# A change to a kernel

A Trainium2 kernel in raw Bass. Each change is traced through the code before it is run; then its result is given, and at the end why.

## The inputs

From the reference program:

~~~python
D_MODEL = 1024
BATCH = 1
SEQ = 1024
DEPTH = 1
DEC_BATCH = 8
DEC_SEQ = 1
PAST_LEN = 8192
PAGE_SIZE = 128
N_MEM = 256
D_MIX = D_MODEL
D_CONV = D_MIX // 2
D_GLA = D_MIX - D_CONV
CONV_W = 31
GLA_HEADS = 4
GLA_DK = D_GLA // 2 // GLA_HEADS
GLA_DV = D_GLA // GLA_HEADS
GLA_RANK = 16
GLA_TAU = 16.0
GLA_CHUNK = 16
XA_HEADS = 4
XA_HD = D_MODEL // XA_HEADS
D_FF = 4 * D_MODEL
EPS = 1e-6
D_IN = 2 * D_CONV + 2 * GLA_HEADS * GLA_DK + GLA_HEADS * GLA_DV + D_GLA + GLA_RANK
kernel_name = 'hybrid_conformer_gla_xattn_decoder_step'
_drawn_inputs = setup_inputs
def setup_inputs(seed: int = 0) -> dict:
    key = jax.random.key(seed)
    ks = jax.random.split(key, 32)
    f32 = jnp.float32
    def nrm(k, shape, scale):
        return scale * jax.random.normal(k, shape, f32)
    return {
        'x_prompt': nrm(ks[0], (BATCH, SEQ, D_MODEL), 1.0),
        'x_sample': nrm(ks[1], (DEC_BATCH, DEC_SEQ, D_MODEL), 1.0),
        'cache_conv': nrm(ks[2], (DEPTH, DEC_BATCH, CONV_W - 1, D_CONV), 0.5),
        'state_gla': nrm(ks[3], (DEPTH, DEC_BATCH, GLA_HEADS, GLA_DK, GLA_DV), 1.0),
        'cache_mem_k': nrm(ks[4], (DEPTH, DEC_BATCH, N_MEM, XA_HEADS, XA_HD), 1.0),
        'cache_mem_v': nrm(ks[5], (DEPTH, DEC_BATCH, N_MEM, XA_HEADS, XA_HD), 1.0),
        'mem_prompt': nrm(ks[6], (BATCH, N_MEM, D_MODEL), 1.0),
        'norm_mix_g': 1.0 + nrm(ks[7], (DEPTH, D_MODEL), 0.02),
        'w_in': nrm(ks[8], (DEPTH, D_MODEL, D_IN), D_MODEL ** -0.5),
        'w_alpha': nrm(ks[9], (DEPTH, GLA_RANK, GLA_HEADS * GLA_DK), GLA_RANK ** -0.5),
        'b_alpha': nrm(ks[10], (DEPTH, GLA_HEADS * GLA_DK), 0.1),
        'w_dw': nrm(ks[11], (DEPTH, CONV_W, D_CONV), CONV_W ** -0.5),
        'b_dw': nrm(ks[12], (DEPTH, D_CONV), 0.02),
        'conv_ln_g': 1.0 + nrm(ks[13], (DEPTH, D_CONV), 0.02),
        'conv_ln_b': nrm(ks[14], (DEPTH, D_CONV), 0.02),
        'gla_norm_g': 1.0 + nrm(ks[15], (DEPTH, GLA_DV), 0.02),
        'w_out': nrm(ks[16], (DEPTH, D_MIX, D_MODEL), D_MIX ** -0.5),
        'norm_xa_g': 1.0 + nrm(ks[17], (DEPTH, D_MODEL), 0.02),
        'mem_norm_g': 1.0 + nrm(ks[18], (DEPTH, D_MODEL), 0.02),
        'w_xq': nrm(ks[19], (DEPTH, D_MODEL, D_MODEL), D_MODEL ** -0.5),
        'w_xk': nrm(ks[20], (DEPTH, D_MODEL, D_MODEL), D_MODEL ** -0.5),
        'w_xv': nrm(ks[21], (DEPTH, D_MODEL, D_MODEL), D_MODEL ** -0.5),
        'w_xo': nrm(ks[22], (DEPTH, D_MODEL, D_MODEL), D_MODEL ** -0.5),
        'norm_ffn_g': 1.0 + nrm(ks[23], (DEPTH, D_MODEL), 0.02),
        'w_up': nrm(ks[24], (DEPTH, D_MODEL, D_FF), D_MODEL ** -0.5),
        'w_down': nrm(ks[25], (DEPTH, D_FF, D_MODEL), D_FF ** -0.5),
        'final_g': 1.0 + nrm(ks[26], (D_MODEL,), 0.02),
    }
def setup_inputs(seed=0):
    import zlib
    import numpy as np
    out = dict(_drawn_inputs(seed))
    spreads = {}
    factors = {'b_dw': 3.599,
     'conv_ln_g': 5.849,
     'conv_ln_b': 7.665,
     'gla_norm_g': 6.857,
     'norm_xa_g': 8.0,
     'mem_norm_g': 2.897,
     'norm_ffn_g': 3.363,
     'final_g': 2.745}
    for name, (base, spread) in spreads.items():
        noise = np.random.default_rng([zlib.crc32(name.encode()), seed]).standard_normal(out[name].shape)
        drawn = base * np.exp(spread * noise) if base else spread * noise
        out[name] = __import__('jax').numpy.asarray(drawn.astype(out[name].dtype))
    for name, factor in factors.items():
        out[name] = (out[name] * factor).astype(out[name].dtype)
    return out
~~~

## The kernel

This version passes the check below. Parts that the changes do not touch are left out, as marked.

~~~python
from contextlib import ExitStack
import concourse.bass as bass
from concourse import mybir
F32 = mybir.dt.float32
F32R = mybir.dt.float32r
I8 = mybir.dt.int8
ALU = mybir.AluOpType
ACT = mybir.ActivationFunctionType
AX = mybir.AxisListType.X
P = 128
D = 1024
KT = D // P
SEQ = 1024
NS = 8
T = NS + SEQ
NB = 3
CB = T // NB
MEM = 256
EPS = 1e-6
DC = 512
CT = DC // P
CW = 31
H = 4
DK = 64
DV = 128
RANK = 16
TAU = 16.0
C = 128
NC_ = SEQ // C
HD = 256
FG = 4
T_KV = 0
T_IN = 16
N_IN = 21
I_A, I_K, I_Q, I_V, I_R = 8, 9, 11, 13, 17
T_OUT = T_IN + N_IN
# ... lines 37 to 41 left out
N_TAPS = CT * CW
ORDER = [("kv", n) for n in range(4)]
for _i in range(12):
    ORDER += [("in", _i), ("kv", 4 + _i)]
ORDER += [("in", _i) for _i in range(12, N_IN)]
# ... lines 47 to 61 stand in the diff
MISC = {name: n for n, name in enumerate(name for p in sorted(AFTER) for name in AFTER[p])}
TAPS_DVE = [(m, w) for m in (0, 2, 3) for w in range(CW)]
TAPS_POOL = [(1, w) for w in range(CW)]
def taps_after(p):
    def upto(q):
        first, last = PLACE["in", 1] + 1, PLACE["in", 12]
# ... lines 68 to 74 left out
P_BDW, P_LNG, P_LNB, P_GLAG, P_BAL = 40, 44, 48, 52, 53
P_WDW = 55
NPAR = P_WDW + CT * CW
def build(nc, a, o):
    names = ExitStack()
    with names:
        base = (nc.sbuf_base + 31) // 32 * 32
        def at(name, offset, shape, dt=F32):
            return nc.alloc_sbuf_tensor_at(name, shape, dt, offset=base + offset)
        def sem(name):
            return names.enter_context(nc.semaphore(name))
        SPLIT = KT * 2 * T * 4
        a_op = at("a_op", 0, [P, KT, 2, T], F32R)
        o1 = SPLIT
        w_split = at("w_split", o1, [P, 2, 2, KT, P], F32R)
        o1 += 2 * 2 * KT * P * 4
        w_raw = at("w_raw", o1, [P, 2, KT, P])
# ... lines 92 to 98 left out
        tmp = at("tmp", o1, [P, 2, T])
# ... lines 100 to 102 left out
        ones = at("ones", o1 + 512, [P, P])
        par = at("par", o1 + 1024, [P, NPAR])
# ... lines 105 to 107 left out
        walpha = at("walpha", o2, [RANK, 2 * P])
        o2 += 1024
        small = at("small", o2, [P, 192])
# ... lines 111 to 118 left out
        o_q = o_y + CT * T * 4
# ... lines 120 to 125 left out
        conv_smp = at("conv_smp", o_cs, [P, CT, NS, CW])
        conv_y = at("conv_y", o_y, [P, CT, T])
        q_t = at("q_t", o_q, [P, 2, T])
        k_t = at("k_t", o_k, [P, 2, T])
        la = at("la", o_z, [P, 2, T])
        v_tok = at("v_tok", o_v, [P, NC_, DC])
        r_t = at("r_t", o_r, [P, H, T])
# ... lines 133 to 135 left out
        x_in = at("x_in", o_y, [P, KT, T])
# ... lines 137 to 141 left out
        msq = at("msq", o_z, [P, KT, MEM])
        sc_t = at("sc_t", o_u, [P, 2, NC_, 2, C])
# ... lines 144 to 150 stand in the diff
        kv = at("kv", ox, [P, 2, 2, 4, MEM], F32R)
        pt = at("pt", ox + 16384, [P, 2, 2, 512], F32R)
        ex = at("ex", ox + 24576, [P, NC_, MEM])
        qzs = at("qzs", o1, [P, KT, 320])
        pz = at("pz", o1 + KT * 320 * 4, [P, 2, H, 80])
        o_cache = o1 + KT * 320 * 4 + 2560
        NCS = 6
# ... lines 158 to 160 left out
        PS = [names.enter_context(nc.psum_tensor(f"ps{i}", [P, NB, 512], F32)) for i in range(2)]
        M = [names.enter_context(nc.psum_tensor(f"m{i}", [P, 512], F32)) for i in range(2)]
        x_part = [sem(f"x_part{i}") for i in range(4)]
# ... lines 164 to 167 left out
        conv_st, conv_lo, gla_lo = sem("conv_st"), sem("conv_lo"), sem("gla_lo")
        zero_s, qzero = sem("zero_s"), sem("qzero")
        goo_s = sem("goo_s")
        vsp, vb_in, smp_s = sem("vsp"), sem("vb_in"), sem("smp_s")
        kx_s2, xr = sem("kx_s2"), [sem("xr0"), sem("xr1")]
        par_in, x_in_s, wa_in, cs_in, st_in = (sem(n) for n in ("par_in", "x_in_s", "wa_in", "cs_in", "st_in"))
        consts, eps_s = sem("consts"), sem("eps_s")
        w_in = [sem("w_in0"), sem("w_in1")]
        w_hi, w_lo = sem("w_hi"), sem("w_lo")
        tile_done = sem("tile_done")
        ps_free = sem("ps_free")
        op_hi, op_lo = sem("op_hi"), sem("op_lo")
# ... lines 180 to 186 left out
        sig_s, u_s, silu_s = sem("sig_s"), sem("u_s"), sem("silu_s")
# ... lines 188 to 190 left out
        yn_s = sem("yn_s")
        lsub_s, lexp_s, lev_s, pp_s, sel_s = (sem(n) for n in ("lsub_s", "lexp_s", "lev_s", "pp_s", "sel_s"))
        qk_in_s, kx_s, qi_s, kt_s, ktr_s, kvp_s, dec_s, st_s, go_s, gor_s = (sem(n) for n in (
            "qk_in_s", "kx_s", "qi_s", "kt_s", "ktr_s", "kvp_s", "dec_s", "st_s", "go_s", "gor_s"))
        ks_s, ksr_s, vb_s, ov_s, stn_s, os_s, osr_s, sdec_s = (sem(n) for n in (
            "ks_s", "ksr_s", "vb_s", "ov_s", "stn_s", "os_s", "osr_s", "sdec_s"))
        gsq_s, gn_s, gnr_s, grs_s, gm_s = (sem(n) for n in ("gsq_s", "gn_s", "gnr_s", "grs_s", "gm_s"))
# ... lines 198 to 207 left out
        def cols(ap):
            return ap.rearrange("p (b c) -> p b c", b=NB)
        def pcols(i):
            return PS[i][:, :, 0:CB]
        def prompt(t2):
            return t2[:, :, NS:T]
        def o_cols(h):
            return small[:, 160:192].rearrange("p (a s b) -> p a s b", a=2, b=2)[:, h // 2, :, h % 2]
        NR = NC_ // 2
# ... lines 217 to 222 left out
        def wait_read(eng, name):
            _, b, n = misc(name)
            eng.wait_ge(misc_free[b], n + 1)
        def unit(u):
# ... lines 227 to 234 left out
        v_spill = nc.dram_tensor("v_spill", (NS, DC), F32, kind="Internal").ap()
        x_spill = nc.dram_tensor("x_spill", (P, KT, T), F32, kind="Internal").ap()
        block = names.enter_context(nc.Block())
        @block.sync
        def _(sp):
            sp.dma_start(m_raw[:, 0:4, :], a["mem"][:, 0:4, :]).then_inc(m_part[0], 16)
# ... lines 241 to 247 stand in the diff
            sp.dma_start(m_raw[:, 4:8, :], a["mem"][:, 4:8, :]).then_inc(m_part[1], 16)
            load_w(1, 1, False)
            for t in range(2, T_XO + 2):
                load_w(t, t % 2)
                for q in range(4):
                    if t == PLACE["kv", 2 * q + 1] + 4:
                        sp.wait_ge(ps_free, PLACE["kv", 2 * q + 1] + 1)
# ... lines 255 to 313 left out
        def _(gp):
            n = 0
            def link(ins):
                nonlocal n
                n += 1
                ins.then_inc(link_g, 1)
                gp.wait_ge(link_g, n)
# ... lines 321 to 329 left out
            for l, s in enumerate(LEVELS):
# ... lines 331 to 333 left out
                link(gp.affine_select(out=odd, in_=odd, compare_op=ALU.is_ge, fill=0.0,
                                      base=0, pattern=[[-2 * s, nb], [0, s]], channel_multiplier=1))
                link(gp.affine_select(out=odd, in_=odd, compare_op=ALU.is_ge, fill=0.0,
                                      base=s if s == 1 else s - 1, pattern=[[2 * s, nb], [0, s]], channel_multiplier=-1))
            link(gp.memset(keep[:, :], 1))
# ... lines 339 to 346 stand in the diff
                ee, eo = even_odd(tmp[:, pair, 0:SEQ], s)
                if u == 2:
                    gp.wait_ge(yn_s, CT)
                if u >= 4:
                    wait_full(gp, ("unit", u - 2, 1))
                if s == 1:
                    gp.tensor_tensor(ee, bo, be, ALU.subtract).then_inc(lsub_s, 1)
                    gp.memset(eo, 0.0).then_inc(lsub_s, 1)
# ... lines 355 to 360 left out
            for p in range(T_OUT):
                lo(p + 2, p % 2)
                for j in range(*taps_after(p)[1]):
                    m, w = TAPS_POOL[j]
                    gp.wait_ge(prod_s, j + 1)
                    if w == 0:
                        gp.engine_nop().then_inc(pool_tap, 1)
# ... lines 368 to 378 stand in the diff
                    if u >= 2 and u + 2 < N_UNITS:
                        level_sub(u + 2)
            for m in range(CT):
                gp.wait_ge(op_hi, 16 + m + 1)
                gp.tensor_tensor(a_op[:, m, 1, :], conv_y[:, m, :], a_op[:, m, 0, :].bitcast(F32), ALU.subtract).then_inc(conv_lo, 1)
            gp.wait_ge(dec_s, 2)
            gp.wait_ge(smp_s, 1)
            gp.wait_ge(vb_in, 64)
# ... lines 387 to 391 left out
            for pair in range(2):
                db = small[:, 16 + pair * NS:16 + (pair + 1) * NS].unsqueeze(2).broadcast_to([P, NS, DV])
                s3 = st_smp[:, pair, :].rearrange("p (s v) -> p s v", s=NS)
# ... lines 395 to 405 left out
        def _(act):
            n = 0
            def link(ins):
                nonlocal n
                n += 1
                ins.then_inc(link_a, 1)
                act.wait_ge(link_a, n)
            def w_high(t, slot, count=None):
                if isinstance(t, int) and t >= N_T:
                    return
                act.wait_ge(w_in[slot], ((t // 2) if isinstance(t, int) else count) * 16 + 16)
                if not isinstance(t, int) or t >= 2:
                    act.wait_ge(tile_done, t - 1)
                act.activation(w_split[:, slot, 0, :, :], w_raw[:, slot, :, :], ACT.Copy).then_inc(w_hi, 1)
            def norm(k, n_sums, width=None):
                blocks = [(b * CB, CB) for b in range(NB)] if width is None else [(0, width)]
                for j, (c0, w) in enumerate(blocks):
                    act.wait_ge(sum_s, n_sums + j + 1)
                    act.activation(rstd[:, c0:c0 + w], M[j % 2][:, 0:w], ACT.Ln, bias=small[:, 128:129],
                                   scale=1.0 / D).then_inc(sumr_s, 1)
# ... lines 426 to 442 stand in the diff
            w_high(1, 1)
            act.wait_ge(eps_s, 1)
            act.wait_ge(sum_s, 1)
            act.activation(m_rstd[:, :], M[0][:, 0:MEM], ACT.Ln, bias=small[:, 128:129], scale=1.0 / D).then_inc(sumr_s, 1)
            act.wait_ge(sumr_s, 1)
            act.activation(m_rstd[:, :], m_rstd[:, :], ACT.Exp, scale=-0.5).then_inc(rstd_s, 1)
            def square(src, dst_first, j, n0):
                if j == 0:
                    act.activation(acc[:, :], src, ACT.Square).then_inc(sq_s, 1)
                else:
                    if j >= 3:
                        act.wait_ge(acc_s, n0 + j - 1)
                    act.activation(tmp[:, j % 2, :], src, ACT.Square).then_inc(sq_s, 1)
            for k in range(KT):
                if k % 2 == 0:
# ... lines 458 to 466 stand in the diff
            def read(name, src, dst, **kw):
                bank, b, _ = misc(name)
                wait_full(act, name)
# ... lines 470 to 480 stand in the diff
                    m, w = TAPS_POOL[j]
                    tap = par[:, P_WDW + m * CW + w:P_WDW + m * CW + w + 1]
# ... lines 483 to 487 left out
                    if w == 0:
                        act.activation(conv_y[:, m, NS:T], conv_in[:, m, w:w + SEQ], ACT.Identity,
                                       bias=par[:, P_BDW + m:P_BDW + m + 1], scale=tap).then_inc(prod_s, 1)
# ... lines 491 to 501 left out
                for name in AFTER.get(p, ()):
# ... lines 503 to 514 left out
                    if name[0] == "mean":
                        j = name[1]
                        read(name, lambda b: b[:, 0:CB], tmp[:, 0, j * CB:(j + 1) * CB], scale=1.0 / DC)
                        if j == NB - 1:
                            for m in range(CT):
# ... lines 520 to 522 left out
                                dst = acc[:, :] if m == 0 else tmp[:, 1, :]
                                act.activation(dst, conv_y[:, m, :], ACT.Square).then_inc(lsq_s, 1)
                    if name[0] == "var":
# ... lines 526 to 528 left out
                        act.activation(tmp[:, 0, j * CB:(j + 1) * CB], bank[:, 0:CB], ACT.Ln,
                                       bias=small[:, 128:129], scale=1.0 / DC).then_inc(misc_free[b], 1)
                        if j == NB - 1:
                            wait_read(act, ("var", 1))
                            wait_read(act, ("var", 2))
                            act.activation(tmp[:, 0, :], tmp[:, 0, :], ACT.Exp, scale=-0.5).then_inc(lnr_s, 1)
                            level_exp(2)
                            level_exp(3)
                for u in UNITS_AFTER.get(p, ()):
# ... lines 538 to 555 stand in the diff
                act.activation(a_op[:, m, 0, :], conv_y[:, m, :], ACT.Copy).then_inc(op_hi, 1)
            for g in range(4):
                act.wait_ge(qi_s, 1)
                read(("kt", g), lambda b: b[:, :].rearrange("p (c a n) -> p c a n", c=2, a=2), k_in[:, 2 * g:2 * g + 2, :, :])
            for r in range(NR):
# ... lines 561 to 582 stand in the diff
                act.wait_ge(ps_free, t + 1)
                if gain is not None:
                    act.activation(b_op[:, m, 0, :], x_res[:, m, :], ACT.Copy,
                                   scale=par[:, gain + m:gain + m + 1]).then_inc(op_hi, 1)
                square(x_res[:, m, :], None, m, n_sq)
# ... lines 588 to 664 left out
                act.dma_start(o["y"][:, m, :], x_res[:, m, :]).then_inc(out_s, 16)
# ... lines 666 to 683 stand in the diff
            def no_wait(k):
                return None
            def sums(need, n_sums, width=None):
                pe.wait_ge(acc_s, need)
                for j, (c0, w) in enumerate(ALL if width is None else [(0, width)]):
# ... lines 689 to 696 left out
            def mv_turn(g):
                def ops(bank):
                    for j in range(2):
                        for mt in range(2):
                            last = pe.transpose(bank[:, (2 * mt + j) * P:(2 * mt + j + 1) * P],
# ... lines 702 to 742 left out
            for p in range(T_OUT):
# ... lines 744 to 755 left out
                for name in AFTER.get(p, ()):
# ... lines 757 to 768 left out
                    if name[0] == "var":
                        pe.wait_ge(lacc_s, CT)
                        channel_sum(*name)
                    if name[0] == "unit":
                        unit_scores(*name[1:])
# ... lines 774 to 781 stand in the diff
                    pe.wait_ge(st_s, 4 * (c - 1))
                for pair in range(2):
# ... lines 784 to 801 stand in the diff
                        last = pe.matmul(dst, v_tok[:, c, h * DV:(h + 1) * DV], sc_t[:, pair, c, par_, :], start=True, stop=(c == 0))
                        if c >= 1:
# ... lines 804 to 809 stand in the diff
                for pair in range(2):
                    for s in range(NS):
                        j = pair * NS + s
                        last = pe.matmul(bank[:, 2 * j:2 * j + 2], st_smp[:, pair, s * DV:(s + 1) * DV],
# ... lines 814 to 834 stand in the diff
                    tile_product(t, t % 2, b_op, ALL, wait_lo(16) if t == T_XQ else no_wait)
# ... lines 836 to 838 left out
            for h in range(H):
# ... lines 840 to 930 left out
        def _(dve):
            n = 0
            def link(ins):
                nonlocal n
                n += 1
                ins.then_inc(link_v, 1)
                dve.wait_ge(link_v, n)
            dve.memset(small[:, 128:129], EPS).then_inc(eps_s, 1)
            def low(dst, src, gain, hi, sem_, need):
                dve.wait_ge(sem_, need)
                if gain is None:
                    return dve.tensor_tensor(dst, src, hi.bitcast(F32), ALU.subtract)
                return dve.scalar_tensor_tensor(out=dst, in0=src, scalar=gain, in1=hi.bitcast(F32),
                                                op0=ALU.mult, op1=ALU.subtract)
# ... lines 945 to 949 left out
            def kv_evac(n):
                p = PLACE["kv", n]
                dve.wait_ge(tile_done, p + 1)
                if n == 0:
                    dve.wait_ge(rstd_s, 1)
                g = n // 2
                if n < 8:
                    dst = m_out[:, g % 2, n % 2, :]
                    if g >= 2 and n % 2 == 0:
                        dve.wait_ge(kvst, 16 * (g - 1))
                else:
                    dst = mvt[:, g % 2, n % 2, :]
                    if g >= 6 and n % 2 == 0:
                        wait_full(dve, ("mv", g - 6))
                dve.tensor_tensor(dst, PS[p % 2][:, 0, 0:MEM], m_rstd[:, :], ALU.mult).then_inc(ps_free, 1)
# ... lines 965 to 978 stand in the diff
                src = conv_in[:, m, w:w + SEQ]
                t_ = par[:, P_WDW + m * CW + w:P_WDW + m * CW + w + 1]
                if w == 0:
                    link(dve.tensor_scalar(dst, src, t_, par[:, P_BDW + m:P_BDW + m + 1], ALU.mult, ALU.add))
                else:
                    link(dve.scalar_tensor_tensor(out=dst, in0=src, scalar=t_, in1=dst, op0=ALU.mult, op1=ALU.add))
            def level_mul(u):
# ... lines 986 to 996 left out
                for par_ in range(2):
                    rows = slice(DK * par_, DK * (par_ + 1))
                    s_ = max(s, 1)
                    dst = qz[u % 2][rows, :].rearrange("p (c a n s) -> p c a n s", c=NC_, a=2, s=s_)[:, :, par_, :, :]
# ... lines 1001 to 1006 left out
            def level_select(u, g):
# ... lines 1008 to 1010 left out
                wait_full(dve, ("unit", u, g))
                dst = sc_t[:, pair, 4 * g:4 * g + 4, :, :].rearrange("p c a (n e s) -> p (c a) n e s", e=2, s=s_)
                e = 0 if l == 0 else 1
                mk = even_odd(mask[:, l, :], s_)[e].unsqueeze(1).broadcast_to([P, 8, C // (2 * s_), s_])
# ... lines 1015 to 1020 stand in the diff
                    dve.wait_ge(tile_done, p + 1)
                    if i == 0:
                        dve.wait_ge(rstd_s, 2)
                        link(dve.memset(conv_in[:, :, 0:CW - 1], 0.0))
# ... lines 1025 to 1045 left out
                    elif i < I_R:
# ... lines 1047 to 1053 left out
                        dve.tensor_tensor(cols(r_t[:, 2 + m % 2, :]), ps, cols(rstd[:, :]), ALU.mult).then_inc(ps_free, 1)
                    else:
                        if i == I_R:
                            dve.wait_ge(pool_tap, CW)
                        if i >= I_R + 2:
                            wait_full(dve, ("v", 3, 2))
# ... lines 1060 to 1065 stand in the diff
                        bank, bk, _ = misc(("z", j))
                        wait_full(dve, ("z", j))
                        dve.tensor_scalar(la[:, pair, b * CB:(b + 1) * CB], bank[:, 0:CB],
                                          par[:, P_BAL + pair:P_BAL + pair + 1], None, ALU.add).then_inc(misc_free[bk], 1)
                if kind == "in" and i == I_Q:
# ... lines 1071 to 1076 left out
                if kind == "in" and i == I_V:
                    link(dve.tensor_copy(small[:, 64:80].rearrange("p (a s) -> p a s", a=2), k_t[:, :, 0:NS]))
                    link(dve.memset(small[:, 80:112], 0.0))
                    for par_ in range(2):
                        rows = slice(DK * par_, DK * (par_ + 1))
                        dst = small[rows, 80:112].rearrange("p (a s b) -> p a s b", a=2, b=2)[:, :, :, par_]
# ... lines 1083 to 1100 stand in the diff
                        dve.tensor_tensor(conv_y[:, m, :], conv_y[:, m, :], tmp[:, 0, :], ALU.subtract).then_inc(mean_s, 1)
                    for m in range(CT):
                        dve.wait_ge(lsq_s, m + 1)
                        if m == 0:
                            dve.engine_nop().then_inc(lacc_s, 1)
# ... lines 1106 to 1112 stand in the diff
                    dve.wait_ge(conv_st, 32)
                    for u in range(2):
                        link(dve.memset(qz[u][:, :], 0.0) if u else dve.memset(qz[0], 0.0))
                    level_mul(0)
                for u in UNITS_AFTER.get(p, ()):
# ... lines 1118 to 1120 left out
                    if u + 1 < N_UNITS and u != 0:
                        level_mul(u + 1)
# ... lines 1123 to 1138 stand in the diff
                    kvp = PS[0][p0:p0 + DK, c % 2, h * DV:(h + 1) * DV]
                    if c == 0:
                        dve.tensor_copy(state[p0:p0 + DK, 0, pair, :], kvp).then_inc(st_s, 1)
                    else:
                        if h == 0:
                            dve.wait_ge(st_s, H * c)
                            dve.wait_ge(dec_s, 1)
# ... lines 1146 to 1170 stand in the diff
                if gain is not None:
                    low(b_op[:, m, 1, :], x_res[:, m, :], par[:, gain + m:gain + m + 1], b_op[:, m, 0, :],
                        op_hi, n_op + m + 1).then_inc(op_lo, 1)
# ... lines 1174 to 1282 left out
def kernel(x_prompt, x_sample, cache_conv, state_gla, cache_mem_k, cache_mem_v, mem_prompt, norm_mix_g, w_in,
# ... lines 1284 to 1309 left out
    par = np.concatenate([feat(mem_norm_g[0]), feat(norm_mix_g[0]), feat(norm_xa_g[0]), feat(norm_ffn_g[0]),
                          feat(final_g), feat(b_dw[0]), feat(conv_ln_g[0]), feat(conv_ln_b[0]),
                          feat(gla_norm_g[0]), feat(b_alpha[0]), wdw], axis=1)
# ... lines 1313 to 1329 left out
    ins = {k: nc.dram_tensor(f"in_{k}", v.shape, F32, kind="ExternalInput").ap() for k, v in arrays.items()}
# ... lines 1331 to 1342 left out
~~~

## The check

Each version is built for the chip and then run in the instruction-level simulator with its race detector on. The run must end, and the outputs must be finite and agree with the reference within bounds. A version can fail by a data race, a semaphore race, a deadlock, NaN or inf, wrong values, a read of memory that it has not written, or a refusal by the build. The simulator fills memory that was never written with NaN and refuses most reads of bytes that still belong to an earlier tile.

## Change 1, to the kernel above

~~~diff
--- before.py
+++ after.py
@@ -47,15 +47,16 @@
 PLACE = {what: t for t, what in enumerate(ORDER)}
 assert len(ORDER) == T_OUT
 N_UNITS = 2 * (len(LEVELS) + 1)
-UNITS_AFTER = {PLACE["in", 17]: range(0, 3), PLACE["in", 18]: range(3, 7), PLACE["in", 19]: range(7, N_UNITS)}
+UNITS_AFTER = {PLACE["in", 16]: range(0, 3), PLACE["in", 17]: range(3, 7), PLACE["in", 18]: range(7, 11),
+               PLACE["in", 19]: range(11, N_UNITS)}
 AFTER = {}
 for _g in range(4):
     AFTER.setdefault(PLACE["kv", 9 + 2 * _g] + 1, []).append(("mv", _g))
 AFTER.setdefault(PLACE["in", I_K], []).extend(("z", j) for j in range(2 * NB))
 for _m in range(4):
     AFTER.setdefault(PLACE["in", I_V + _m + 1], []).extend(("v", _m, g) for g in range(3))
-AFTER[PLACE["in", I_V + 2]].extend(("mean", b) for b in range(NB))
-AFTER[PLACE["in", I_V + 3]].extend(("var", b) for b in range(NB))
+AFTER[PLACE["in", I_V + 1]].extend(("mean", b) for b in range(NB))
+AFTER[PLACE["in", I_V + 2]].extend(("var", b) for b in range(NB))
 for _p, _us in UNITS_AFTER.items():
     AFTER.setdefault(_p, []).extend(("unit", u, g) for u in _us for g in range(2))
 AFTER[T_OUT - 1] = [("kt", g) for g in range(4)] + [("smp", 0)]
@@ -144,7 +145,8 @@
         qz = [acc[:, 0:SEQ], at("qz1", o_cs, [P, SEQ])]
         k_in = at("k_in", o_k, [P, NC_, 2, P])
         state = at("state", o_z, [P, NC_, 2, DV])
-        sq_t = at("sq_t", o_q, [P, H, T])
+        sq_t = at("sq_t", (KT - 2) * 2 * T * 4, [P, H, T])
+        lnv = at("lnv", o_q, [P, H, T])
         st_smp = tmp[:, :, 0:SEQ]
         vb = [acc[:, 0:NS * DV], at("vb1", o_cs, [P, NS * DV])]
         ox = o1 + SPLIT
@@ -241,7 +243,7 @@
             sp.dma_start(par[:, :], a["par"]).then_inc(par_in, 16)
             def load_w(t, slot, wait=True):
                 if wait:
-                    sp.wait_ge(w_lo, t - 1)
+                    sp.wait_ge(w_lo, t * 2 - 2)
                 src = WT[t] if isinstance(t, int) else WT[bass.ds(t, 1)].rearrange("a p k n -> (a p) k n")
                 sp.dma_start(w_raw[:, slot, :, :], src).then_inc(w_in[slot], 16)
             load_w(0, 0, False)
@@ -339,8 +341,10 @@
             gp.memset(keep[:, :].rearrange("p (c n) -> p c n", n=C)[:, :, 0:1], 0).then_inc(consts, 1)
             def lo(t, slot):
                 gp.wait_ge(w_hi, t + 1)
-                gp.tensor_tensor(w_split[:, slot, 1, :, :], w_raw[:, slot, :, :],
-                                 w_split[:, slot, 0, :, :].bitcast(F32), ALU.subtract).then_inc(w_lo, 1)
+                for k in (0, KT // 2):
+                    part = slice(k, k + KT // 2)
+                    gp.tensor_tensor(w_split[:, slot, 1, part, :], w_raw[:, slot, part, :],
+                                     w_split[:, slot, 0, part, :].bitcast(F32), ALU.subtract).then_inc(w_lo, 1)
             def level_sub(u):
                 l, pair, s = unit(u)
                 be, bo = even_odd(la[:, pair, NS:T], s)
@@ -368,11 +372,11 @@
                     else:
                         gp.wait_ge(pool_tap, j)
                         gp.tensor_tensor(conv_y[:, m, NS:T], conv_y[:, m, NS:T], prod[:, j % 2, 0:SEQ], ALU.add).then_inc(pool_tap, 1)
-                if p == PLACE["in", I_V + 1]:
+                if p == PLACE["in", I_V]:
                     gp.wait_ge(dve_tap, 1)
                     gp.wait_ge(conv_st, 32)
                     gp.memset(sc_t[:, :, :, :, :], 0.0).then_inc(zero_s, 1)
-                if p == PLACE["in", I_V + 3]:
+                if p == PLACE["in", I_V + 2]:
                     level_sub(2)
                     level_sub(3)
                 for u in UNITS_AFTER.get(p, ()):
@@ -426,17 +430,19 @@
                 act.wait_ge(sumr_s, n_sums + len(blocks))
                 w = blocks[-1][0] + blocks[-1][1]
                 act.activation(rstd[:, 0:w], rstd[:, 0:w], ACT.Exp, scale=-0.5).then_inc(rstd_s, 1)
-            act.dma_start(x_in[:, 0:2, :], a["x"][:, 0:2, :]).then_inc(x_part[0], 16)
-            for i in range(1, 4):
+            def load_x(i):
                 act.dma_start(x_in[:, 2 * i:2 * i + 2, :], a["x"][:, 2 * i:2 * i + 2, :]).then_inc(x_part[i], 16)
-            act.dma_start(walpha[:, :], a["w_alpha"]).then_inc(wa_in, 16)
-            act.dma_start(conv_smp[:, :, :, :], a["conv_cache"]).then_inc(cs_in, 16)
             act.wait_ge(par_in, 16)
+            load_x(0)
             for k in range(KT):
                 if k % 4 == 0:
                     act.wait_ge(m_part[k // 4], 16)
                 if k == 4:
                     w_high(0, 0)
+                    for i in range(1, 4):
+                        load_x(i)
+                    act.dma_start(walpha[:, :], a["w_alpha"]).then_inc(wa_in, 16)
+                    act.dma_start(conv_smp[:, :, :, :], a["conv_cache"]).then_inc(cs_in, 16)
                 act.activation(m_op[:, k, 0, :], m_raw[:, k, :], ACT.Copy,
                                scale=par[:, G_MEM + k:G_MEM + k + 1]).then_inc(op_hi, 1)
             act.activation(msq[:, :, :], m_raw[:, :, :], ACT.Square).then_inc(sq_s, 1)
@@ -458,9 +464,10 @@
                     act.wait_ge(x_part[k // 2], 16)
                 act.activation(a_op[:, k, 0, :], x_in[:, k, :], ACT.Copy,
                                scale=par[:, G_MIX + k:G_MIX + k + 1]).then_inc(op_hi, 1)
-                square(x_in[:, k, :], None, k, 1)
                 if k % 2 == 1:
                     w_high(2 + k // 2, (k // 2) % 2)
+            for k in range(KT):
+                square(x_in[:, k, :], None, k, 1)
             def level_exp(u):
                 act.wait_ge(lsub_s, 2 * (u - 1))
                 act.activation(tmp[:, u % 2, 0:SEQ], tmp[:, u % 2, 0:SEQ], ACT.Exp, scale=1.0 / TAU).then_inc(lexp_s, 1)
@@ -470,11 +477,21 @@
                 act.activation(dst, src(bank), ACT.Copy, **kw).then_inc(misc_free[b], 1)
             for p in range(T_OUT):
                 kind, i = ORDER[p]
+                if p == T_OUT - 1:
+                    act.wait_ge(kx_s, 1)
+                    act.activation(tmp[:, :, 0:SEQ], tmp[:, :, 0:SEQ], ACT.Exp, scale=1.0 / TAU).then_inc(kx_s2, 1)
+                    last = prompt(la).rearrange("p a (c n) -> p a c n", n=C)[:, :, :, C - 1]
+                    act.activation(small[:, 0:16].rearrange("p (a c) -> p a c", a=2), last, ACT.Exp,
+                                   scale=1.0 / TAU).then_inc(dec_s, 1)
+                    act.activation(small[:, 16:32].rearrange("p (a s) -> p a s", a=2), la[:, :, 0:NS], ACT.Exp,
+                                   scale=1.0 / TAU).then_inc(dec_s, 1)
+                    act.wait_ge(dec_s, 2)
+                    act.activation(prompt(la), prompt(la), ACT.Exp, scale=1.0 / TAU).then_inc(kx_s2, 1)
                 if p >= 4:
+                    w_high(p + 2, p % 2)
                     if kind == "in" and i < 8 and i % 2 == 1:
                         act.wait_ge(ps_free, p + 1)
                         act.activation(tmp[:, 1, :], tmp[:, 1, :], ACT.Sigmoid).then_inc(sig_s, 1)
-                    w_high(p + 2, p % 2)
                     if p == 4:
                         norm(1, 1)
                 for j in range(*taps_after(p)[1]):
@@ -538,18 +555,10 @@
                     if u >= 2 and u + 2 < N_UNITS:
                         level_exp(u + 2)
                 if p == PLACE["in", I_R]:
+                    act.wait_ge(yn_s, CT)
                     for m in range(CT):
                         act.activation(conv_y[:, m, :], conv_y[:, m, :], ACT.Silu, bias=par[:, P_LNB + m:P_LNB + m + 1],
                                        scale=par[:, P_LNG + m:P_LNG + m + 1]).then_inc(ysil_s, 1)
-            act.wait_ge(kx_s, 1)
-            act.activation(tmp[:, :, 0:SEQ], tmp[:, :, 0:SEQ], ACT.Exp, scale=1.0 / TAU).then_inc(kx_s2, 1)
-            last = prompt(la).rearrange("p a (c n) -> p a c n", n=C)[:, :, :, C - 1]
-            act.activation(small[:, 0:16].rearrange("p (a c) -> p a c", a=2), last, ACT.Exp,
-                           scale=1.0 / TAU).then_inc(dec_s, 1)
-            act.activation(small[:, 16:32].rearrange("p (a s) -> p a s", a=2), la[:, :, 0:NS], ACT.Exp,
-                           scale=1.0 / TAU).then_inc(dec_s, 1)
-            act.wait_ge(dec_s, 2)
-            act.activation(prompt(la), prompt(la), ACT.Exp, scale=1.0 / TAU).then_inc(kx_s2, 1)
             act.wait_ge(tile_done, T_OUT)
             for m in range(CT):
                 act.wait_ge(ysil_s, m + 1)
@@ -561,22 +570,29 @@
                 act.wait_ge(go_s, r + 1)
                 act.activation(sc_t[:, :, 2 * r:2 * r + 2, 1, :], go_bank[r % 2][1][:, :].rearrange(
                     "p (c a n) -> p a c n", c=2, a=2), ACT.Copy).then_inc(goo_s, 1)
-            act.wait_ge(gor_s, NR)
-            act.wait_ge(goo_s, NR)
-            for h in range(H):
-                act.activation(sq_t[:, h, NS:T].rearrange("p (c n) -> p c n", n=C), sc_t[:, h // 2, :, h % 2, :],
-                               ACT.Square).then_inc(gsq_s, 1)
+                act.wait_ge(goo_s, r + 1)
+                act.wait_ge(gor_s, r + 1)
+                for pair in range(2):
+                    dst = sq_t[:, 2 * pair:2 * pair + 2, NS + 2 * C * r:NS + 2 * C * (r + 1)]
+                    act.activation(dst.rearrange("p b (c n) -> p c b n", n=C), sc_t[:, pair, 2 * r:2 * r + 2, :, :],
+                                   ACT.Square).then_inc(gsq_s, 1)
             act.wait_ge(osr_s, 1)
             for h in range(H):
                 act.activation(sq_t[:, h, 0:NS], o_cols(h), ACT.Square).then_inc(gsq_s, 1)
             for h in range(H):
-                act.wait_ge(gn_s, h + 1)
-                act.activation(cols(sq_t[:, h, :]), PS[0][:, :, 0:CB], ACT.Ln, bias=small[:, 128:129],
-                               scale=1.0 / DV).then_inc(gnr_s, 1)
-                act.wait_ge(gnr_s, h + 1)
-                act.activation(sq_t[:, h, :], sq_t[:, h, :], ACT.Exp, scale=-0.5).then_inc(grs_s, 1)
+                for j in range(NB):
+                    n_ = NB * h + j
+                    act.wait_ge(gn_s, n_ + 1)
+                    act.activation(lnv[:, h, j * CB:(j + 1) * CB], M[n_ % 2][:, 0:CB], ACT.Ln, bias=small[:, 128:129],
+                                   scale=1.0 / DV).then_inc(gnr_s, 1)
+            act.wait_ge(gn_s, NB * H)
+            for h in range(H):
+                act.wait_ge(gnr_s, NB * (h + 1))
+                act.activation(sq_t[:, h, :], lnv[:, h, :], ACT.Exp, scale=-0.5).then_inc(grs_s, 1)
             for h in range(H):
                 act.wait_ge(gm_s, 3 * (h + 1))
+                if h >= 2:
+                    act.wait_ge(gla_lo, h - 1 if h == 2 else h)
                 act.activation(a_op[:, CT + h, 0, :], sq_t[:, h, :], ACT.Copy).then_inc(op_hi, 1)
             act.wait_ge(gst, 32)
             def residual_tile(t, m, gain, n_op, n_sq):
@@ -666,18 +682,20 @@
             act.wait_ge(out_s, 16 * KT)
         @block.tensor
         def _(pe):
-            def tile_product(t, slot, src, blocks, k_wait):
-                pe.wait_ge(w_lo, t + 1)
-                if not isinstance(t, int) or t >= 2:
-                    pe.wait_ge(ps_free, t - 1)
+            def tile_product(t, slot, src, blocks, k_wait, ks=range(KT)):
                 ps = PS[slot]
-                for k in range(KT):
+                for k in ks:
+                    if k == 0 and (not isinstance(t, int) or t >= 2):
+                        pe.wait_ge(ps_free, t - 1)
+                    if k % (KT // 2) == 0:
+                        pe.wait_ge(w_lo, t * 2 + (1 + k // (KT // 2)))
                     k_wait(k)
                     for j, (wp, xp) in enumerate(((0, 0), (0, 1), (1, 0))):
                         for b, (c0, w) in enumerate(blocks):
                             last = pe.matmul(ps[:, b, 0:w], w_split[:, slot, wp, k, :], src[:, k, xp, c0:c0 + w],
                                              start=(k == 0 and j == 0), stop=(k == KT - 1 and j == 2))
-                last.then_inc(tile_done, 1)
+                if ks[-1] == KT - 1:
+                    last.then_inc(tile_done, 1)
             ALL = [(b * CB, CB) for b in range(NB)]
             def wait_lo(n0):
                 return lambda k: pe.wait_ge(op_lo, n0 + k + 1)
@@ -774,8 +792,7 @@
             pe.wait_ge(qi_s, 1)
             for g in range(4):
                 key_turn(g)
-            pe.wait_ge(ps_free, T_OUT)
-            for c in range(NC_):
+            def chunk_sum(c):
                 if c % 2 == 0:
                     wait_read(pe, ("kt", c // 2))
                 if c >= 2:
@@ -784,18 +801,16 @@
                     last = pe.matmul(PS[0][:, c % 2, pair * 256:(pair + 1) * 256], k_in[:, c, pair, :],
                                      v_tok[:, c, pair * 256:(pair + 1) * 256], start=True, stop=True)
                 last.then_inc(kvp_s, 1)
-            wait_read(pe, ("unit", N_UNITS - 1, 0))
-            wait_read(pe, ("unit", N_UNITS - 1, 1))
-            pe.wait_ge(qi_s, 2)
-            for r in range(NR):
-                pe.wait_ge(st_s, 4 * (2 * r + 1) if r else 4 * NC_ - 4 * 6)
-                if r == 1:
-                    pe.wait_ge(st_s, 4 * NC_)
+            def outputs(r):
+                if r >= 1:
+                    pe.wait_ge(st_s, 4 * (2 * r + 1))
                 if r >= 2:
                     pe.wait_ge(gor_s, r - 1)
                     pe.wait_ge(goo_s, r - 1)
                 for j in range(4):
                     c, pair = 2 * r + j // 2, j % 2
+                    if r == 0 and c == 1:
+                        pe.wait_ge(st_s, 4)
                     for par_ in range(2):
                         h, p0 = 2 * pair + par_, DK * par_
                         dst = go_bank[r % 2][par_][:, j * C:(j + 1) * C]
@@ -804,6 +819,20 @@
                             last = pe.matmul(dst, state[p0:p0 + DK, c - 1, pair, :],
                                              q_t[p0:p0 + DK, pair, NS + C * c:NS + C * (c + 1)], start=False, stop=True)
                 last.then_inc(go_s, 1)
+            pe.wait_ge(ps_free, T_OUT)
+            for g in range(2):
+                wait_read(pe, ("unit", N_UNITS - 1, g))
+            for c in range(4):
+                chunk_sum(c)
+            pe.wait_ge(qi_s, 2)
+            for r in range(NR):
+                outputs(r)
+                for c in (2 * r + 4, 2 * r + 5):
+                    if c < NC_:
+                        chunk_sum(c)
+            def wait_conv(k):
+                pe.wait_ge(conv_lo, k + 1)
+            tile_product(T_OUT, T_OUT % 2, a_op, ALL, wait_conv, range(0, CT))
             pe.wait_ge(stn_s, 2)
             pe.wait_ge(smp_s, 1)
             def sample_out(bank):
@@ -814,21 +843,21 @@
                                          small[:, 80 + 2 * j:82 + 2 * j], start=True, stop=True)
                 return last
             fill(("smp", 0), sample_out)
-            for h in range(H):
-                pe.wait_ge(gsq_s, H + h + 1)
-                if h >= 1:
-                    pe.wait_ge(gnr_s, h)
-                for j in range(NB):
-                    last = pe.matmul(PS[0][:, j, 0:CB], ones[:, :], sq_t[:, h, j * CB:(j + 1) * CB], start=True, stop=True)
-                last.then_inc(gn_s, 1)
-            def wait_mix(k):
-                if k < CT:
-                    pe.wait_ge(conv_lo, k + 1)
-                else:
-                    pe.wait_ge(gla_lo, k - CT + 1)
-            for m in range(KT):
+            pe.wait_ge(gsq_s, 2 * NR + H)
+            wait_read(pe, ("smp", 0))
+            for n_ in range(H * NB):
+                h, j = divmod(n_, NB)
+                if n_ >= 2:
+                    pe.wait_ge(gnr_s, n_ - 1)
+                pe.matmul(M[n_ % 2][:, 0:CB], ones[:, :], sq_t[:, h, j * CB:(j + 1) * CB], start=True, stop=True).then_inc(gn_s, 1)
+            def wait_gla(k):
+                pe.wait_ge(gla_lo, k - CT + 1)
+            tile_product(T_OUT + 1, (T_OUT + 1) % 2, a_op, ALL, no_wait, range(0, CT))
+            for t in (T_OUT, T_OUT + 1):
+                tile_product(t, t % 2, a_op, ALL, wait_gla, range(CT, KT))
+            for m in range(2, KT):
                 t = T_OUT + m
-                tile_product(t, t % 2, a_op, ALL, wait_mix if m == 0 else no_wait)
+                tile_product(t, t % 2, a_op, ALL, no_wait)
             def q_tiles(h):
                 for j in range(2):
                     t = T_XQ + 2 * h + j
@@ -965,14 +994,15 @@
             for k in range(KT):
                 low(a_op[:, k, 1, :], x_in[:, k, :], par[:, G_MIX + k:G_MIX + k + 1], a_op[:, k, 0, :],
                     op_hi, 8 + k + 1).then_inc(op_lo, 1)
+                if k % 2 == 0:
+                    kv_evac(k // 2)
+            for k in range(KT):
                 dve.wait_ge(sq_s, 1 + k + 1)
                 if k == 0:
                     dve.engine_nop().then_inc(acc_s, 1)
                 else:
                     dve.wait_ge(acc_s, 1 + k)
                     dve.tensor_tensor(acc[:, :], acc[:, :], tmp[:, k % 2, :], ALU.add).then_inc(acc_s, 1)
-                if k % 2 == 0:
-                    kv_evac(k // 2)
             def tap(j):
                 m, w = TAPS_DVE[j]
                 dst = conv_y[:, m, NS:T]
@@ -1015,6 +1045,16 @@
                 dve.copy_predicated(dst[:, :, :, e, :], mk, bank[:, :].rearrange("p (x n s) -> p x n s", x=8, s=s_)).then_inc(misc_free[b], 1)
             for p in range(4, T_OUT):
                 kind, i = ORDER[p]
+                if p == T_OUT - 1:
+                    b4 = prompt(la).rearrange("p a (c n) -> p a c n", n=C)
+                    endb = b4[:, :, :, C - 1:C].broadcast_to([P, 2, NC_, C])
+                    kx = tmp[:, :, 0:SEQ]
+                    dve.tensor_tensor(kx.rearrange("p a (c n) -> p a c n", n=C), endb, b4, ALU.subtract).then_inc(kx_s, 1)
+                    dve.wait_ge(kx_s2, 1)
+                    dve.tensor_tensor(kx, kx, prompt(k_t), ALU.mult).then_inc(qi_s, 1)
+                    dve.wait_ge(kx_s2, 2)
+                    dve.tensor_tensor(prompt(q_t), prompt(q_t), prompt(la), ALU.mult).then_inc(qi_s, 1)
+                    dve.wait_ge(qi_s, 2)
                 if kind == "kv":
                     kv_evac(i)
                 else:
@@ -1060,6 +1100,13 @@
                         dve.tensor_tensor(cols(r_t[:, i - I_R, :]), ps, cols(rstd[:, :]), ALU.mult).then_inc(ps_free, 1)
                 for j in range(*taps_after(p)[0]):
                     tap(j)
+                if kind == "in" and i == 7:
+                    for m in range(CT):
+                        wd = par[:, P_WDW + m * CW:P_WDW + (m + 1) * CW].unsqueeze(1).broadcast_to([P, NS, CW])
+                        pr = tmp[:, 0, 0:NS * CW].rearrange("p (s w) -> p s w", s=NS)
+                        link(dve.tensor_tensor(pr, conv_smp[:, m, :, :], wd, ALU.mult))
+                        link(dve.tensor_reduce(conv_y[:, m, 0:NS], pr, AX, ALU.add))
+                        link(dve.tensor_scalar(conv_y[:, m, 0:NS], conv_y[:, m, 0:NS], par[:, P_BDW + m:P_BDW + m + 1], None, ALU.add))
                 if kind == "in" and i == I_K:
                     for j in range(2 * NB):
                         pair, b = divmod(j, NB)
@@ -1083,18 +1130,12 @@
                         link(dve.tensor_copy(dst, q_t[rows, :, 0:NS]))
                     dve.engine_nop().then_inc(smp_s, 1)
                     dve.engine_nop().then_inc(dve_tap, 1)
-                    for m in range(CT):
-                        wd = par[:, P_WDW + m * CW:P_WDW + (m + 1) * CW].unsqueeze(1).broadcast_to([P, NS, CW])
-                        pr = tmp[:, 0, 0:NS * CW].rearrange("p (s w) -> p s w", s=NS)
-                        link(dve.tensor_tensor(pr, conv_smp[:, m, :, :], wd, ALU.mult))
-                        link(dve.tensor_reduce(conv_y[:, m, 0:NS], pr, AX, ALU.add))
-                        link(dve.tensor_scalar(conv_y[:, m, 0:NS], conv_y[:, m, 0:NS], par[:, P_BDW + m:P_BDW + m + 1], None, ALU.add))
-                if kind == "in" and i == I_V + 1:
+                if kind == "in" and i == I_V:
                     dve.wait_ge(pool_tap, CW)
                     link(dve.tensor_tensor(acc[:, :], conv_y[:, 0, :], conv_y[:, 1, :], ALU.add))
                     link(dve.tensor_tensor(acc[:, :], acc[:, :], conv_y[:, 2, :], ALU.add))
                     dve.tensor_tensor(acc[:, :], acc[:, :], conv_y[:, 3, :], ALU.add).then_inc(y_s, 1)
-                if kind == "in" and i == I_V + 2:
+                if kind == "in" and i == I_V + 1:
                     for b in range(NB):
                         wait_read(dve, ("mean", b))
                     for m in range(CT):
@@ -1106,7 +1147,7 @@
                         else:
                             dve.wait_ge(lacc_s, m)
                             dve.tensor_tensor(acc[:, :], acc[:, :], tmp[:, 1, :], ALU.add).then_inc(lacc_s, 1)
-                if kind == "in" and i == I_V + 3:
+                if kind == "in" and i == I_V + 2:
                     dve.wait_ge(lnr_s, 1)
                     for m in range(CT):
                         dve.tensor_tensor(conv_y[:, m, :], conv_y[:, m, :], tmp[:, 0, :], ALU.mult).then_inc(yn_s, 1)
@@ -1123,16 +1164,7 @@
                     elif u == 0:
                         level_mul(1)
                     level_select(u, 1)
-            b4 = prompt(la).rearrange("p a (c n) -> p a c n", n=C)
-            endb = b4[:, :, :, C - 1:C].broadcast_to([P, 2, NC_, C])
-            kx = tmp[:, :, 0:SEQ]
-            dve.tensor_tensor(kx.rearrange("p a (c n) -> p a c n", n=C), endb, b4, ALU.subtract).then_inc(kx_s, 1)
-            dve.wait_ge(kx_s2, 1)
-            dve.tensor_tensor(kx, kx, prompt(k_t), ALU.mult).then_inc(qi_s, 1)
-            dve.wait_ge(kx_s2, 2)
-            dve.tensor_tensor(prompt(q_t), prompt(q_t), prompt(la), ALU.mult).then_inc(qi_s, 1)
-            dve.wait_ge(qi_s, 2)
-            for c in range(NC_):
+            def state_after(c):
                 dve.wait_ge(kvp_s, c + 1)
                 for h in range(H):
                     p0, pair = DK * (h % 2), h // 2
@@ -1146,25 +1178,33 @@
                         dve.scalar_tensor_tensor(out=state[p0:p0 + DK, c, pair, :], in0=state[p0:p0 + DK, c - 1, pair, :],
                                                  scalar=small[p0:p0 + DK, pair * NC_ + c:pair * NC_ + c + 1], in1=kvp,
                                                  op0=ALU.mult, op1=ALU.add).then_inc(st_s, 1)
+            for c in range(4):
+                state_after(c)
             for r in range(NR):
                 dve.wait_ge(go_s, r + 1)
                 dve.tensor_copy(sc_t[:, :, 2 * r:2 * r + 2, 0, :], go_bank[r % 2][0][:, :].rearrange(
                     "p (c a n) -> p a c n", c=2, a=2)).then_inc(gor_s, 1)
+                for c in (2 * r + 4, 2 * r + 5):
+                    if c < NC_:
+                        state_after(c)
             bank, b, _ = misc(("smp", 0))
             wait_full(dve, ("smp", 0))
             dve.tensor_copy(small[:, 160:192], bank[:, 0:32]).then_inc(osr_s, 1)
-            for h in range(H):
-                dve.wait_ge(grs_s, h + 1)
-                dve.wait_ge(osr_s, 1)
-                s3 = sq_t[:, h, NS:T].rearrange("p (c n) -> p c n", n=C)
-                dve.tensor_tensor(s3, s3, sc_t[:, h // 2, :, h % 2, :], ALU.mult).then_inc(gm_s, 1)
-                dve.tensor_tensor(sq_t[:, h, 0:NS], sq_t[:, h, 0:NS], o_cols(h), ALU.mult).then_inc(gm_s, 1)
-                dve.wait_ge(silu_s, h + 1)
-                dve.wait_ge(gm_s, 3 * h + 2)
-                dve.scalar_tensor_tensor(out=sq_t[:, h, :], in0=sq_t[:, h, :], scalar=par[:, P_GLAG:P_GLAG + 1],
-                                         in1=r_t[:, h, :], op0=ALU.mult, op1=ALU.mult).then_inc(gm_s, 1)
-            for h in range(H):
-                low(a_op[:, CT + h, 1, :], sq_t[:, h, :], None, a_op[:, CT + h, 0, :], op_hi, 20 + h + 1).then_inc(gla_lo, 1)
+            for h in range(H + 1):
+                if h < H:
+                    dve.wait_ge(grs_s, h + 1)
+                    dve.wait_ge(osr_s, 1)
+                    s3 = sq_t[:, h, NS:T].rearrange("p (c n) -> p c n", n=C)
+                    dve.tensor_tensor(s3, s3, sc_t[:, h // 2, :, h % 2, :], ALU.mult).then_inc(gm_s, 1)
+                    dve.tensor_tensor(sq_t[:, h, 0:NS], sq_t[:, h, 0:NS], o_cols(h), ALU.mult).then_inc(gm_s, 1)
+                    dve.wait_ge(silu_s, h + 1)
+                    dve.wait_ge(gm_s, 3 * h + 2)
+                    dve.scalar_tensor_tensor(out=sq_t[:, h, :], in0=sq_t[:, h, :], scalar=par[:, P_GLAG:P_GLAG + 1],
+                                             in1=r_t[:, h, :], op0=ALU.mult, op1=ALU.mult).then_inc(gm_s, 1)
+                if h >= 1:
+                    if h == 3:
+                        dve.wait_ge(gla_lo, 2)
+                    low(a_op[:, CT + h - 1, 1, :], sq_t[:, h - 1, :], None, a_op[:, CT + h - 1, 0, :], op_hi, 20 + h).then_inc(gla_lo, 1)
             def residual_tile(t, m, gain, n_op, n_sq):
                 dve.wait_ge(tile_done, t + 1)
                 dve.tensor_tensor(cols(x_res[:, m, :]), cols(x_res[:, m, :]), pcols(t % 2), ALU.add).then_inc(ps_free, 1)
~~~

### Trace

1. The diff, hunk by hunk.
   - `UNITS_AFTER`, `AFTER`: mean, var and unit turns move one tile earlier.
   - `sq_t` moves to the byte offset of `a_op[:, 6]`; `lnv` takes `o_q`.
   - SP `load_w`: wait becomes `t * 2 - 2`. Pool `lo`: two halves, two `w_lo` increments.
   - Pool: the `sc_t` memset and `level_sub(2)`, `level_sub(3)` go one tile earlier.
   - ACT: x loads, squares, `w_high` and the kx/decay block move, and a `yn_s` wait is added; squares of the outputs go per r; the Ln reads `M` and writes `lnv`; a_op high parts get `gla_lo` waits.
   - PE: `tile_product` takes `ks`; chunk sums and outputs are interleaved; tile T_OUT's k = 0..3 runs straight after the outputs; the norm sums use `M`.
   - DVE: squares loop, kx block, sample convolution, mean/var steps, `state_after`, and the final h loop with `low` one behind.

2. Tile numbers. `ORDER` has 4 kv, 24 alternating and 9 more entries, so T_OUT = 37; in 13 is 29, in 16 is 32, in 19 is 35 and in 20 is 36. Means now sit at 30, vars at 31, units from 32. Does `level_exp(2)` at p = 31 wait on something behind it? It needs `level_sub(2)` from Pool at p = 31, which needs `yn_s` = 4 from DVE's in 15 block at 31, which needs `lnr_s`. ACT issues the Exp carrying `lnr_s` before `level_exp(2)`. No cycle.

3. `w_lo`. `lo(t)` leaves the count at 2(t+1). `load_w(t)` overwrites the slot of tile t-2 and waits 2t-2 = 2(t-1), exactly both halves of t-2. PE waits 2t+1 at k = 0 and 2t+2 at k = 4. For t = 37 these are 75 and 76, and Pool's p = 35 gives them. Consistent in the printed users.

4. Startup. ACT's `w_high(5)` at k = 7 waits `tile_done` 4. Tile 3 needs `ps_free` 2, from `kv_evac(1)` at DVE k = 2, which needs only tile 1. DVE no longer waits for squares in that loop, so moving the squares after it closes no cycle. `square` j = 3 waits `acc_s` 3, and DVE's second loop supplies it.

5. `sq_t` over `a_op`. One T-row is 4T bytes; `sq_t` row 0 is `a_op[6, 0]`, row 1 is `a_op[6, 1]`, row 2 is `a_op[7, 0]`, row 3 is `a_op[7, 1]`. Does the high part for h = 2 destroy row 0 too soon? ACT waits `gla_lo` 1, after `low` for h = 0 read row 0. The `low` for h = 2 overwrites row 1; `if h == 3: dve.wait_ge(gla_lo, 2)` puts it after row 1's last DVE read, and ACT's read of row 1 is behind `op_hi`. ACT h = 3 overwrites row 2 after `gla_lo` 3. The last `low` writes row 3 from row 3, element on element. Tile T_OUT's early half reads only k = 0..3, so it does not meet these rows. Closed.

6. kx block at p = 36. DVE raises `kx_s` before any wait on ACT in that block; ACT then raises `kx_s2`, `dec_s`, `kx_s2`. DVE waits 1, then 2. ACT's `tile_done` for `w_high(38)` needs tile 36, whose `ps_free` need is 35, already given. No cycle.

7. PSUM in the interleave. PE now runs: chunks 0..3, outputs(0), chunks 4, 5, outputs(1), chunks 6, 7, outputs(2), outputs(3), then `tile_product(T_OUT, T_OUT % 2, a_op, ALL, wait_conv, range(0, CT))`. Chunk sums write `PS[0][:, c % 2, ...]`, banks 0 and 1 of PS[0]. Tile 37 writes all three banks of `PS[1]`. `go_bank`'s definition is left out. Each of its four entries is read as `c=2, a=2, n` = 128 columns of fp32, 512 in all: a full 2 KiB bank. The Trainium skill gives eight banks per partition; PS[0] and PS[1] take three each and M two.

8. Can tile 37 start while output banks are unread? Before outputs(r), r >= 2, PE waits `gor_s` and `goo_s` at r - 1. Outputs(3) therefore waits for 2, which covers r = 0 and r = 1. After it, the banks of r = 2 and r = 3 may all be unread: four banks. The early product waits `ps_free` 36 (already passed by `pe.wait_ge(ps_free, T_OUT)`), `w_lo` 75, and `conv_lo` 1..4. `conv_lo` comes from Pool after `op_hi` 17..20, which ACT raises before it touches `kt`. None depends on `gor_s` or `goo_s`. In the old code the first write of tile 37 came after the `gsq_s` waits, which ACT raised only after `act.wait_ge(gor_s, NR)` and `act.wait_ge(goo_s, NR)`. That ordering is gone at this point. So if any `go_bank` entry lies in PS[1], PE overwrites it beside the DVE or ACT read.

9. Can all four entries avoid PS[1]? Then they come from PS[0]'s three banks and M's two, so at least one is PS[0] bank 0 or 1.
   - If it is in `go_bank[0]`: outputs(0) waits only `st_s` 4, plus the earlier chunk waits. Chunk 3's issue needed `st_s` 8, so the sums of chunks 2 and 3 may be unread in both banks when outputs(0) writes.
   - If it is in `go_bank[1]`: outputs(1) waits `st_s` 12, so chunks 0..2 are read, but chunk 3's issue and chunk 5's wait of 16 only bring the count to chunks 0..3. Sums 4 and 5 may be unread in banks 0 and 1 when outputs(1) writes.
   
   The old `st_s` wait for `4 * NC_` at r = 1 guarded that second layout and has been removed. Either layout conflicts, so the hidden definition does not rescue the order.

10. Does queue order help? Both parties are on different engines: PE writes, while DVE (`tensor_copy` of entry 0) and ACT (Copy of entry 1) read. The Trainium skill says engines synchronise only through semaphores, and that a TensorE write and another engine's read of one bank at once is a collision with wrong data, so a semaphore must guard by bank. No such wait stands between these accesses.

11. Remaining places. The M-bank norm sums wait `gsq_s` 12 and `wait_read(pe, ("smp", 0))`, then alternate with `gnr_s` n_-1; the reads of M[n_ % 2] two turns back are covered. `lnv` over q_t is written after `gn_s`, itself after all `gsq_s`, so the outputs' reads of q_t are over. Tile 38's early half in PS[0] follows the norm sums. These hold.

12. Weighing. Startup, `w_lo` and the sq_t overlay close. What remains is unordered PSUM access around the outputs: most likely tile 37's first half into PS[1] against the reads of the last outputs, otherwise output banks against unread chunk sums. A conflict exists for every four distinct banks `go_bank` could hold. Nothing earlier was found to stop the run, so the race detector should report a data race in PSUM.

Verdict before the run: it fails with a data race (chance of passing: 6 in 100).

### Result

The version failed with a data race.

~~~text
PsumBankConflict: PSUM bank conflict (core 0): PE WRITE(ps1) and the earlier DVE READ(ps1) both use PSUM bank 3, partitions 0-31, and nothing orders them: the earlier instruction is DVE instruction #326 and engine PE is only synchronized with DVE instructions through #321.
Prior Instruction I-8136 : DVE TensorCopy wait:S[go_s]>=3 out=[dt.float32@sc_t_83_set+1024:[[4096, 128], [2048, 2], [256, 2], [1, 128]]] in=[dt.float32@ps1_set:[[1536, 128], [128, 2], [256, 2], [1, 128]]]  update:S[gor_s]++1
Current Instruction I-4150 :  PE Matmult wait:S[conv_lo]>=1 out=[dt.float32@ps1_set:[[1536, 128], [1, 344]]] in=[dt.float32r@a_op_49_set:[[16512, 128], [1, 344]], dt.float32r@w_split_50_set+2048:[[4096, 128], [1, 128]]] start_tensor_calc=True stop_tensor_calc=False tile_size=(128, 128) tile_position=(0, 0) 
~~~

## Trying a fix

Step 8 found this: PE's `ps1` write, waiting only `conv_lo` 1, is tile 37's first matmul. DVE #326, waiting `go_s` 3 in bank 3, is the r = 2 copy; PE's synchronization ends at #321. Tile 37 needs every `gor_s` and `goo_s` increment before its early half.

~~~diff
--- before.py
+++ after.py
@@ -833,4 +833,6 @@
             def wait_conv(k):
                 pe.wait_ge(conv_lo, k + 1)
+            pe.wait_ge(gor_s, NR)
+            pe.wait_ge(goo_s, NR)
             tile_product(T_OUT, T_OUT % 2, a_op, ALL, wait_conv, range(0, CT))
             pe.wait_ge(stn_s, 2)
~~~

Both counts end at `NR` = 4, one increment per r on each engine, so every DVE and ACT read of the output banks precedes tile 37. Those reads need only work PE has already issued, so no cycle arises. The early half still runs ahead of the norm sums. The remaining risk is a second fault behind this point: the `sq_t` overlay, the norm sums in `M`, or left-out users of `w_lo` and `gn_s`. Chance of passing: 77 in 100.

The patched version deadlocked.

~~~text
DeadlockException: Deadlock detected!
simulate(): machine quiescent with 54 timeline(s) still parked — deadlock:
  core 0 I-1119: parked on SemWait { wait: SyncWait { sync_type: semaphore, id: 194, ant_name: Some("gn_s"), wait_mode: sem_ge_imm, wait_value: Some(1), wait_reg: None }, receive_overhead_ns: 8 }
  core 0 I-1121: parked on DeviceAcquire { device: Engine { engine: Activation, component: WAIT_STAGE }, role: OTHER, parts: DeviceParts { mask: 65535, mode: 0 } }
  core 0 I-1123: parked on DeviceAcquire { device: Engine { engine: Activation, component: WAIT_STAGE }, role: OTHER, parts: DeviceParts { mask: 65535, mode: 0 } }
  core 0 I-1125: parked on DeviceAcquire { device: Engine { engine: Activation, component: WAIT_STAGE }, role: OTHER, parts: DeviceParts { mask: 65535, mode: 0 } }
[cut]
~~~

### A second try, on top of the first

The run shows the first fault gone: the report names no PSUM conflict, and a second fault that it hid now shows. In the printed, cut part ACT is parked on `gn_s` >= 1, which PE's first norm sum raises. ACT has passed `osr_s`, so the sample turn is filled and copied, and its squares bring `gsq_s` to 2 * 4 + 4 = 12, what PE asks for. PE then runs the added `wait_read(pe, ("smp", 0))`, which wants this turn's count in `misc_free`. DVE's copy of that bank ends in `.then_inc(osr_s, 1)` and raises no `misc_free`, so PE never gets past it. The repair must wait on the signal this read does give, `osr_s` 1. Changing PE's wait leaves the counts of both semaphores alone.

~~~diff
--- before.py
+++ after.py
@@ -847,5 +847,5 @@
             fill(("smp", 0), sample_out)
             pe.wait_ge(gsq_s, 2 * NR + H)
-            wait_read(pe, ("smp", 0))
+            pe.wait_ge(osr_s, 1)
             for n_ in range(H * NB):
                 h, j = divmod(n_, NB)
~~~

DVE raises `osr_s` on completing the only read of the sample bank, without needing `gn_s`, so PE can start the norm sums and `M` stays guarded. The twelve sums then alternate with `gnr_s`, and the `gla_lo` waits of the last h loops form no cycle in the printed order. What can still fail is code not yet reached: the `sq_t` rows over `a_op`, the split tiles, and left-out users of `w_lo`. Chance of passing: 82 in 100.

The patched version passed the check.

The passing run confirms both waits together; neither was tested alone in a passing version, and the patched version was not run on a chip. The patch cures both faults. It gives up the overlap of tile 37's early half with the last output copies. Try 2's `osr_s` wait adds no order, since ACT waits `osr_s` 1 before the squares that complete `gsq_s` 12. Try 2 is therefore wrong that the repair must wait on `osr_s`: dropping the `wait_read` line leaves the same order. PE's own parked line is not in the printed part of the deadlock message, and the definition of `misc` is left out, so PE's place is inferred from the code; the passing run bears it out. No printed line shows another place to mend.

## Why change 1 failed

The rule that decides the first fault is in the Trainium skill's PSUM page: a PE write and another engine's access to one bank and quadrant need a semaphore between them. Before the change, tile 37 followed PE's `gsq_s` waits, and ACT raised those only after `gor_s` and `goo_s` reached NR. The page reports error 1004 and wrong data for an overlap, so the run can also go wrong on a chip.

The second fault is a hang. A wait for at least a count ends only if something raises that same semaphore far enough, and a read of the right bank that raises another one does not serve. Before the change no `wait_read` of the sample turn stood there: PE's norm sums wrote PS[0], not `M`, and waited for `gsq_s` and, from the second head on, `gnr_s`.

The trace in hindsight. The forecast of a data race was right, by the real cause. Step 8 decided it.

Step 11 is false: "The M-bank norm sums wait `gsq_s` 12 and `wait_read(pe, ("smp", 0))`", closed with "These hold". The printed read ends in `.then_inc(osr_s, 1)` and gives `misc_free` no increment. The run of the first try deadlocked there, and the patched version, which waits `osr_s` 1 instead, passed.

Steps 7 to 9 worked around `go_bank`, whose definition is left out. The message settles that `go_bank[0][0]` is in PS[1]. Step 9 treats only layouts that avoid PS[1], so its case does not arise, and the patched version keeps the interleaving of chunk sums and outputs.

Step 1 is false in one detail: not all unit turns move one tile earlier, since `PLACE["in", 19]: range(11, N_UNITS)` leaves the units from 11 on where they were. The fault does not turn on it.

To carry over. When a matmul tile is moved ahead of work whose waits used to order it, check that every reader of its PSUM banks, the last two turns of a double buffer included, is still awaited. For an added wait, check that some instruction raises that very semaphore to the awaited count without itself waiting on what comes behind the wait. Any signal ordered after the read guards the bank, so first check whether an existing wait already does.
